# A change to a kernel

A Trainium2 kernel in raw Bass. Each change is traced through the code before it is run; then its result is given, and at the end why.

## The inputs

From the reference program:

~~~python
D_MODEL = 1024
BATCH = 1
SEQ = 512
DEPTH = 2
N_MIXERS = 2
N_META = 16
EXPAND = 2
E_POOL = EXPAND * D_MODEL
POOL_WINDOWS = (2, 4, 8, 16)
N_POOL_GROUPS = len(POOL_WINDOWS)
POOL_GROUP_DIM = E_POOL // N_POOL_GROUPS
E_HGRN = EXPAND * D_MODEL
HGRN_HEAD_DIM = 128
N_HGRN_HEADS = E_HGRN // HGRN_HEAD_DIM
CHUNK = 64
PAD_FRONT = (-N_META) % CHUNK
N_POOL_LAYERS = (DEPTH + 1) // 2
N_HGRN_LAYERS = DEPTH // 2
EPS = 1e-6
N_Q_HEADS = 8
N_KV_HEADS = 2
HEAD_DIM = 64
ATTN_WIDTH = N_Q_HEADS * HEAD_DIM
KV_WIDTH = N_KV_HEADS * HEAD_DIM
WINDOW = 128
ATTN_BLOCK = 128
GMLP_GROUPS = 4
GMLP_GROUP_DIM = 128
GMLP_WIDTH = GMLP_GROUPS * GMLP_GROUP_DIM
CHUNK_2 = 128
SPLITS = (ATTN_WIDTH, KV_WIDTH, KV_WIDTH, ATTN_WIDTH,
          GMLP_WIDTH, GMLP_WIDTH, GMLP_WIDTH, D_MODEL, D_MODEL)
IN_WIDTH = sum(SPLITS)
ALPHA = (2 * DEPTH) ** 0.25
BETA = (8 * DEPTH) ** -0.25
LN_EPS = 1e-5
_drawn_inputs = setup_inputs
def setup_inputs(seed=0):
    out = dict(first_inputs(seed))
    for name, value in second_inputs(seed + 1).items():
        if name != "x":
            out[name + "_2"] = value
    return out
def setup_inputs(seed=0):
    import zlib
    import numpy as np
    out = dict(_drawn_inputs(seed))
    spreads = {}
    factors = {'b_in_2': 8.0,
     'attn_sinks_2': 200.0,
     'gmlp_ln_g_2': 53.878,
     'gmlp_ln_b_2': 50.789,
     'w_spatial_2': 3.029,
     'b_spatial_2': 53.983,
     'b_out_2': 2.807,
     'w_branch_attn_2': 4.01}
    for name, (base, spread) in spreads.items():
        noise = np.random.default_rng([zlib.crc32(name.encode()), seed]).standard_normal(out[name].shape)
        drawn = base * np.exp(spread * noise) if base else spread * noise
        out[name] = __import__('jax').numpy.asarray(drawn.astype(out[name].dtype))
    for name, factor in factors.items():
        out[name] = (out[name] * factor).astype(out[name].dtype)
    return out
~~~

## The kernel

This version passes the check below. Parts that the changes do not touch are left out, as marked.

~~~python
from contextlib import ExitStack
import concourse.bass as bass
from concourse import mybir
F32 = mybir.dt.float32
F32R = mybir.dt.float32r
I32 = mybir.dt.int32
ALU = mybir.AluOpType
ACT = mybir.ActivationFunctionType
AX_X = mybir.AxisListType.X
P = 128
D = 1024
KT = D // P
META = 16
SEQ = 512
# ... lines 15 to 21 left out
CH = SEQ // P
# ... lines 23 to 90 left out
def program(nc, a, out):
    with ExitStack() as ctx:
        def sb(name, shape, dt=F32, where=ctx):
            return where.enter_context(nc.sbuf_tensor(name, shape, dt))
        def sem(name):
            return ctx.enter_context(nc.semaphore(name))
        acc = [ctx.enter_context(nc.psum_tensor(f"acc{s}", [P, 2, 512], F32)) for s in range(2)]
        aux = ctx.enter_context(nc.psum_tensor("aux", [P, 2, 512], F32))
        aux2 = ctx.enter_context(nc.psum_tensor("aux2", [P, 2, 512], F32))
# ... lines 100 to 116 left out
        ident = sb("ident", [P, P])
# ... lines 118 to 121 left out
        sq = [sqs[:, s, :] for s in range(2)]
        rstd = sb("rstd", [P, T])
        xns = sb("xns", [P, 2, T])
        xn = [xns[:, s, :] for s in range(2)]
# ... lines 126 to 151 left out
        with ExitStack() as in_b:
            fb, kb, gb = [], [], []
            q_second = sb("q_second", [P, 3, SEQ], where=in_b)
            for p in range(2):
                if p:
                    q_first = sb("q_first", [P, 3, SEQ], where=in_b)
                for bufs, name, w in ((fb, "fb", T), (kb, "kb", T), (gb, "gb", SEQ)):
# ... lines 159 to 163 left out
                    bufs.append([sb(f"{name}{p}{x}", [P, w], where=in_b) for x in range(2)])
# ... lines 165 to 179 left out
            kt = [sq[x][:, 0:SEQ - P].rearrange("p (c d) -> p c d", c=CH - 1) for x in range(2)]
            ktm = [sb(f"ktm{x}", [P, P], where=in_b) for x in range(2)]
            st = [sb(f"st{x}", [P, CH, P], where=in_b) for x in range(2)]
            og = [sq[x][:, 0:SEQ] for x in range(2)]
# ... lines 184 to 195 left out
        nd = sb("nd", [P, 2 * P], where=in_c)
# ... lines 197 to 205 left out
        sb("y_place", [P, PAD_C], where=in_c)
        with ExitStack() as before_g:
            ws = sb("ws", [P, 4, P], where=before_g)
# ... lines 209 to 215 stand in the diff
            qs_a = sb("qs_a", [P, 4, SEQ], F32R, where=made_from)
            za = sb("za", [P, 4, SEQ], where=made_from)
            ug = sb("ug", [P, 4, SEQ], where=made_from)
            zg = sb("zg", [P, 4, SEQ], where=made_from)
        yah = sb("yah", [P, 4, SEQ], F32R, where=in_c)
        yal = sb("yal", [P, 4, SEQ], F32R, where=in_c)
        ygh = sb("ygh", [P, 4, SEQ], F32R, where=in_c)
        ygl = sb("ygl", [P, 4, SEQ], F32R, where=in_c)
        with ExitStack() as before_m:
            kf = sb("kf", [P, SEQ], where=before_m)
            vf = sb("vf", [P, SEQ], where=before_m)
# ... lines 227 to 238 stand in the diff
        junk = sqs[:, :, :].rearrange("p s t -> p (s t)")[:, 0:D]
        def tokens_only(x):
            return x[:, :, :].rearrange("p k t -> p (k t)")[:, META:META + KT * SEQ].rearrange("p (k t) -> p k t", k=KT)
# ... lines 242 to 253 left out
        c_landed, mask_landed = sem("c_landed"), sem("mask_landed")
# ... lines 255 to 277 left out
        lc_landed, ws_full, ws_ready = sem("lc_landed"), sem("ws_full"), sem("ws_ready")
        sigc_ready = sem("sigc_ready")
        qs_high, qs_low = sem("qs_high"), sem("qs_low")
        kc_high, kc_low = sem("kc_high"), sem("kc_low")
        vn_step = sem("vn_step")
# ... lines 283 to 289 stand in the diff
        mix_full, yg_step = sem("mix_full"), sem("yg_step")
        yghi_ready, yglo_ready = sem("yghi_ready"), sem("yglo_ready")
        m_ready, mhi_ready, mlo_ready = sem("m_ready"), sem("mhi_ready"), sem("mlo_ready")
# ... lines 293 to 298 left out
        x_ready, xt_full, xthi_ready, xtlo_ready = (sem("x_ready"), sem("xt_full"), sem("xthi_ready"),
                                                    sem("xtlo_ready"))
        gb_landed, out_sent = sem("gb_landed"), sem("out_sent")
        passed = {"sp": sem("passed_sp"), "pool": sem("passed_pool"), "dve": sem("passed_dve")}
        def wait_apart(eng, name, *waits):
            for s, v in waits:
                eng.wait_ge(s, v)
            eng.sem_inc(passed[name], 1)
# ... lines 307 to 314 left out
        def split_hi(act, kind, m, landed, freed):
            act.wait_ge(raw_landed[(m // 2) % RAW], landed)
            if freed is not None:
                act.wait_ge(lin_done, freed)
            act.activation(piece(whi, kind, m), raw_view(kind, m), ACT.Copy).then_inc(hi_ready, 1)
        def split_lo(dve, kind, m, before):
            dve.wait_ge(hi_ready, before + m + 1)
            dve.tensor_tensor(piece(wlo, kind, m), raw_view(kind, m), piece(whi, kind, m),
                              ALU.subtract).then_inc(lo_ready, 1)
        def products(pe, dst, stat, mov, first, last):
            pe.matmul(dst, stat[0], mov[0], start=first, stop=False)
            pe.matmul(dst, stat[0], mov[1], start=False, stop=False)
            return pe.matmul(dst, stat[1], mov[0], start=False, stop=last)
        def unit(pe, slot, kind, m, half, K, rhs, tokens, k_wait=None, mid=None, late=None):
            hi, lo = piece(whi, kind, m), piece(wlo, kind, m)
            cols = slice(128 * half, 128 * half + 128)
            parts = [(0, 0 if rhs is of_xc else META, SEQ)] if tokens == SEQ else [(0, 0, TH), (1, TH, TH)]
            for n, (bank, t0, w) in enumerate(parts):
                for k in range(K):
                    if n == 0 and k_wait is not None:
# ... lines 335 to 337 left out
                    if mid is not None and k == K // 2 - 1 and tokens == SEQ:
                        mid()
                    if late is not None and n == 1 and k == K // 2 - 1:
                        late()
                if mid is not None and n == 0 and tokens == T:
# ... lines 343 to 350 left out
        def weighted_hi(act, v, k, wcol):
            act.activation(xhi[:, k, :], h[:, k, :], ACT.Copy, scale=vec1[:, wcol + k:wcol + k + 1])\
               .then_inc(xhi_ready, 1)
        def weighted_lo(dve, v, k, wcol):
            dve.wait_ge(xhi_ready, 8 * v + k + 1)
            dve.scalar_tensor_tensor(out=xlo[:, k, :], in0=h[:, k, :], scalar=vec1[:, wcol + k:wcol + k + 1],
                                     in1=xhi[:, k, :], op0=ALU.mult, op1=ALU.subtract).then_inc(xlo_ready, 1)
# ... lines 358 to 367 left out
        def x_turned(k):
            return (aux, aux2)[k % 4 // 2][:, k % 2, :]
# ... lines 370 to 421 left out
        def first_products(pe, par, x):
            l0 = first_at(par, x)
            both = qall[x][:, l0:l0 + 2, :]
            for c, n in [(c, n) for c in range(CH) for n in range(4)]:
                rows = slice(32 * n, 32 * n + 32)
# ... lines 427 to 430 left out
        def level_products(pe, level, par, x):
# ... lines 432 to 437 left out
            for c, n in [(c, n) for c in range(CH) for n in range(4)] if level <= MASKED else []:
                rows = slice(32 * n, 32 * n + 32)
# ... lines 440 to 516 left out
        def b_vector_step(dve, s, pair, par, z=(zhib, zlob)):
            def scores_read(level, x):
# ... lines 519 to 532 left out
                elif level > MASKED:
                    for n in range(64 // m):
                        rows = slice(2 * m * n, 2 * m * n + m)
# ... lines 536 to 576 left out
            elif s == S_KV:
                for x in range(2):
# ... lines 579 to 583 left out
                    dve.tensor_copy(st[x][:, 0, :], aux2[:, x, 0:P]).then_inc(st_ready, 1)
# ... lines 585 to 596 left out
            elif s == S_ON:
                for x in range(2):
# ... lines 599 to 604 left out
                    if par:
                        done = dve.scalar_tensor_tensor(out=og[x][:, :], in0=aux2[:, x, :], scalar=weight,
                                                        in1=gb[par][x][:, :], op0=ALU.mult, op1=ALU.mult)
                    for q in range(0 if par else 4):
                        rows = turned_rows[:, SEQ * x + P * q:SEQ * x + P * q + P].rearrange("p (c i) -> p c i", c=CH)
                        done = dve.scalar_tensor_tensor(out=by_chunks(og[x][:, :])[:, :, q, :], in0=rows, scalar=weight,
# ... lines 611 to 613 left out
                for x in range(2):
                    dve.wait_ge(zbhi_ready, 2 * pair + x + 1)
                    at = 2 * par + x
                    dve.tensor_tensor(z[1][:, at, :], og[x][:, :], z[0][:, at, :], ALU.subtract)\
                       .then_inc(zblo_ready, 1)
        def outputs_blocks(dve, pair):
            for x in range(2):
                dve.wait_ge(on_ready, 1 + 2 * pair + x + 1)
                dve.transpose(st[x].rearrange("p c d -> p (c d)").rearrange("p (b c i) -> p c b i", b=4, c=CH),
                              by_chunks(xn[x][:, 0:SEQ])).then_inc(ot_blocks, 1)
        def b_scalar_step(act, s, pair, par, z=(zhib, zlob)):
            if 1 <= s < GROUPS:
                g = s - 1
                m = 2 ** (2 * g + 1)
                for x in range(2):
                    act.wait_ge(q_step, q_after(pair, 2 * g + 1, x))
                    act.activation(first_halves(q_of(2 * g + 3, par, x), m), first_halves(q_of(2 * g + 2, par, x), m),
                                   ACT.Copy).then_inc(q_copied, 1)
                lo = 0 if m < META else META
                for x in range(2):
                    act.wait_ge(k_step, k_after(pair, 2 * g + 1, x))
                    act.activation(second_halves(k_of(2 * g + 3, par, x)[:, lo:T], m),
                                   second_halves(k_of(2 * g + 2, par, x)[:, lo:T], m), ACT.Copy)\
                       .then_inc(k_copied, 1)
            elif s == S_KT:
                for x in range(2):
                    act.wait_ge(kt_full, 2 * pair + x + 1)
                    act.activation(kt[x][:, :, :], aux[:, x, 0:3 * P].rearrange("p (c d) -> p c d", c=3),
                                   ACT.Copy).then_inc(kt_ready, 1)
                    act.activation(ktm[x][0:META, :], aux[0:META, x, 3 * P:4 * P], ACT.Copy).then_inc(kt_ready, 1)
            elif s == S_O:
                for x in range(2):
                    act.wait_ge(o_full, 2 * pair + x + 1)
                    for c in range(CH):
                        done = act.activation(sq[x][:, P * c:P * c + P], aux[:, x, P * c:P * c + P],
# ... lines 649 to 653 left out
                for x in range(2):
                    for c in range(CH):
                        r = CH * x + c
                        done = act.activation(xn[x][:, P * c:P * c + P], aux[:, x, P * c:P * c + P], ACT.Copy,
                                              scale=om[:, 24 + r:25 + r])
                    done.then_inc(on_ready, 1)
            elif s == S_ON:
                for x in range(2):
                    act.wait_ge(zb_ready, 1 + 2 * pair + x + 1)
                    act.activation(z[0][:, 2 * par + x, :], og[x][:, :], ACT.Copy).then_inc(zbhi_ready, 1)
        def pair_units(i, part):
            if part == "first":
# ... lines 666 to 670 left out
        def pair_half(part, i):
            if part == "first":
                return UB // 2
            if part == "last":
                return U7 // 2
            return UB // 2 + (4 if part == "odd" else 8) + (B_STEPS // 2) * i
# ... lines 677 to 682 stand in the diff
        for entry in C_PLAN:
            stage, index, kind, m, half, u = entry
            if kind == "vg":
# ... lines 686 to 701 left out
        def c_slots():
            att = 0
            order = []
            for entry in C_PLAN:
                stage, index, kind, m, half, u = entry
# ... lines 707 to 718 stand in the diff
                        side.append(("mix", index))
                    order.append((entry, q, side))
            return order
# ... lines 722 to 744 left out
        def _(sp):
            def const(dst, src):
                sp.dma_start(dst, src).then_inc(const_landed, 16)
            def x_part(rows, cols, landed):
                sp.dma_start(xt[:, rows.start // P:rows.stop // P, cols],
                             a["x"][0][rows, cols].rearrange("(c p) n -> p c n", p=P)).then_inc(landed, 16)
# ... lines 751 to 754 left out
            sp.dma_start(ident[:, :], a["c_ident"]).then_inc(first_landed, 16)
# ... lines 756 to 837 left out
            for i in range(DEPTH):
# ... lines 839 to 855 left out
                for n, (kind, src) in enumerate(chunks):
                    N = C_PIECES // 2 * i + n
                    if n == len(chunks) - 2:
                        sp.wait_ge(yalo_ready, 4 * i + 4)
# ... lines 860 to 872 left out
        def _(pool):
# ... lines 874 to 877 left out
            for k in range(1, KT):
# ... lines 879 to 881 left out
                pool.tensor_tensor(xn[0], sq[0] if k == 1 else xn[0], sq[k % 2], ALU.add).then_inc(sq_summed, 1)
# ... lines 883 to 919 left out
            pool.dma_start(nd[:, :], a["c_nd"]).then_inc(c_landed, 16)
            pool.dma_start(causal[:, :], a["c_causal"]).then_inc(c_landed, 16)
# ... lines 922 to 925 left out
        def _(pe):
# ... lines 927 to 940 left out
            def first_rows():
                pe.wait_ge(first_landed, 32)
                pe.transpose(acc[0][:, 0, NW0:FNW], rows1[NW0:FNW, :], ident[NW0:FNW, NW0:FNW]).then_inc(vec_full, 1)
# ... lines 944 to 948 left out
            def vectors():
                pe.wait_ge(const_landed, 16 * 6)
                pe.wait_ge(rstd_first, 2)
                pe.transpose(aux2[:, 0, 0:N_V1], rows1[:, :], ident[0:N_V1, 0:N_V1]).then_inc(vec_full, 1)
                pe.transpose(aux2[:, 1, 0:N_V2], rows2[:, :], ident[0:N_V2, 0:N_V2]).then_inc(vec_full, 1)
# ... lines 954 to 1063 left out
            def b_pair(i, part, process):
                pair, u0, p0 = pair_units(i, part)
                slot = 0
                def side():
# ... lines 1068 to 1071 left out
                for j, (what, x) in enumerate(PAIR_UNITS):
                    pe.wait_ge(acc_done[x], pair_half(part, i) + j // 2)
                    pe.wait_ge(lo_ready, p0 + j + 1 + CREDIT)
                    first = part == "first" and j == 0
                    unit(pe, x, "k8", j, 0, KT, of_x, T if what in "fi" else SEQ,
                         (lambda k: pe.wait_ge(xlo_ready, KT + k + 1)) if first else None, side,
# ... lines 1078 to 1086 left out
            b_pair(None, "first", None)
# ... lines 1088 to 1096 left out
            def g2_part(c, j):
# ... lines 1098 to 1100 left out
                for n in range(4):
                    pe.matmul(dst[:, P * n:P * n + P], h[:, 4 * j + n, META + P * c:META + P * c + P],
                              ident[:, :], start=(n == 0), stop=False, is_transpose=True)
# ... lines 1104 to 1116 left out
            def g3_part(dst, c, j, tiles, first, last):
                for k in tiles:
# ... lines 1119 to 1123 left out
                    mm = products(pe, dst[:, j, :], (zh[:, P * c:P * c + P], zl[:, P * c:P * c + P]),
                                  (hi[:, k % 2, :], lo[:, k % 2, :]), first and k == tiles[0],
# ... lines 1126 to 1140 left out
            def turn(b, c):
                pe.wait_ge(x_ready, 4 * b + c + 1)
                pe.wait_ge(xtlo_ready, 4 * b + c)
                dst = aux2
                for k in range(KT):
                    mm = pe.transpose(dst[:, k // 4, P * (k % 4):P * (k % 4) + P],
                                      xr[:, c, P * k:P * k + P], ident[:, :])
# ... lines 1148 to 1160 left out
            for j in range(2):
                g3_part(acc[1], 3, j, (0, 1, 2, 3), True, True)
                if j == 0:
# ... lines 1164 to 1172 stand in the diff
                        for x in range(2):
# ... lines 1174 to 1187 stand in the diff
                    lo = 0 if b else P
                    keys = slice(P * (b - 1) + lo, P * (b + 1))
                    for x in range(2):
                        q = qs[2 * p + x][:, P * b:P * b + P]
# ... lines 1192 to 1207 stand in the diff
                    for c in range(CH):
                        mm = pe.transpose(aux2[:, 0, P * c:P * c + P], vf[:, P * c:P * c + P], ident[:, :])
                    mm.then_inc(vtc_full, 1)
                elif what == "ws":
                    pe.wait_ge(lc_landed, 96 * i + 96)
                    for g in range(4):
# ... lines 1214 to 1221 stand in the diff
                    pe.wait_ge(yg_step, 1 + 12 * i + max(3 * n - 2, 0))
                    for c in range(CH):
                        mm = pe.matmul(aux[:, 1, P * c:P * c + P], vn[:, c, P * n:P * n + P], wst[:, n, :],
# ... lines 1225 to 1271 left out
            def wo_second(i, c):
                if c >= 2:
                    pe.wait_ge(y1_ready, 4 * i + c - 1)
                if i == DEPTH - 1 and c == CH - 1:
                    for dst, cols in ((aux[:, 1, 0:LAST], slice(0, LAST)), (aux2[:, 0, 0:512 - LAST], slice(LAST, 512))):
# ... lines 1277 to 1300 left out
            for i in range(DEPTH):
# ... lines 1302 to 1306 left out
                for (stage, index, kind, m, half, u), q, side in C_ORDER:
# ... lines 1308 to 1323 left out
                    else:
                        k_wait = None
                        if stage in ("bra", "brg"):
                            y, ready = ((yah, yal), yalo_ready) if stage == "bra" else ((ygh, ygl), yglo_ready)
# ... lines 1328 to 1333 left out
                    for what, n in side:
                        side_tensor(i, what, n)
                wo_first(i)
                for c in range(CH):
# ... lines 1338 to 1344 stand in the diff
            act.dma_start(mt[:, :], a["meta_tokens"]).then_inc(meta_landed, 16)
            act.dma_start(raw[0][:, 0:512].rearrange("p (k n) -> p k n", n=256), w_in_a[:, 0:2, 0:256])\
               .then_inc(first_half, 16)
            act.dma_start(xt[:, 0:2, 2 * P:4 * P], a["x"][0][0:2 * P, 2 * P:4 * P].rearrange("(c p) n -> p c n", p=P))\
               .then_inc(x_landed[1], 16)
            def row_squares(half, tiles):
                cols = slice(4 * P * half, 4 * P * half + 4 * P)
                act.wait_ge(x_landed[2 * half + 1], 16 if half else 32)
                for c in tiles:
                    if half and c < 2:
                        act.wait_ge(sx_ready, c + 1)
                    place = xsq[:, c, :] if c < 2 else (xn if half else sq)[c - 2][:, 0:4 * P]
                    act.activation(place, xt[:, c, cols], ACT.Square, accum_out=ss[:, c, half:half + 1])\
                       .then_inc(sx_ready, 1)
            def x_high(k):
                act.wait_ge(xt_turned, k + 1)
                act.activation(xhi[:, k, META:T], x_turned(k), ACT.Copy,
                               scale=vec1[:, NW0 + k:NW0 + k + 1]).then_inc(xhi_ready, 1)
            def half_hi(m):
                act.activation(piece(whi, "k8", m)[:, 0:4, :], raw_view("k8", m)[:, 0:4, :], ACT.Copy)\
                   .then_inc(half_high, 1)
            def rest_hi(m):
                act.activation(piece(whi, "k8", m)[:, 4:KT, :], raw_view("k8", m)[:, 4:KT, :], ACT.Copy)\
# ... lines 1368 to 1374 left out
            act.activation(xhi[:, :, 0:META], meta_w, ACT.Copy).then_inc(meta_high, 1)
# ... lines 1376 to 1398 left out
            act.activation(rstd[:, META:T], aux2[:, 0, :], ACT.Copy).then_inc(rstd_first, 1)
            act.activation(rstd[:, 0:META], aux2[:, 1, 0:META], ACT.Copy).then_inc(rstd_first, 1)
# ... lines 1401 to 1407 left out
            def u_hi(G, n):
                act.wait_ge(win_step, 1 + WIN_AT[G] + (G + 3) * (n + 1))
                act.activation(uhi[:, n, :], pu[n % 2][:, :], ACT.Copy).then_inc(uhi_ready, 1)
            for i in range(A_ITERS):
                for u, (gg, stage, n, kind, m, half) in enumerate(A_PLAN):
# ... lines 1413 to 1422 left out
                    if stage == "grp":
                        act.wait_ge(acc_done[slot], UA // 2 + (A_UNITS // 2) * i + u // 2 + 1)
                        act.activation(zhia[:, n, :], pz[slot][:, :], ACT.Copy).then_inc(zahi_ready, 1)
# ... lines 1426 to 1430 left out
                    if stage == "out" and G == NG - 1:
# ... lines 1432 to 1435 left out
                        act.activation(sq[n % 2][:, :], h[:, n, :], ACT.Square).then_inc(sq_ready, 1)
# ... lines 1437 to 1439 left out
            def b_pair(i, part, process, after):
# ... lines 1441 to 1443 left out
                def side():
# ... lines 1445 to 1504 left out
            b_pair(None, "first", None, "k8")
# ... lines 1506 to 1513 left out
            def last_norm_scalar():
                pair = 2 * NG - 1
                for x in range(2):
                    act.wait_ge(o_full, 2 * pair + x + 1)
                    for c in range(CH):
                        done = act.activation(sq[x][:, P * c:P * c + P], aux[:, x, P * c:P * c + P],
# ... lines 1520 to 1525 left out
                for c in range(CH):
                    done = act.activation(xn[1][:, P * c:P * c + P], aux[:, 1, P * c:P * c + P], ACT.Copy,
                                          scale=om[:, 24 + CH + c:25 + CH + c])
                done.then_inc(on_second, 1)
            for s in range(STEPS):
# ... lines 1531 to 1534 left out
                if s in (1, 2):
                    c = 1 + s
                    act.wait_ge(ht_full, c - 1)
                    act.activation(xr[:, c, :].rearrange("p (j n) -> p j n", j=2), acc[c % 2][:, :, :],
                                   ACT.Copy).then_inc(acc_done[c % 2], 1)
# ... lines 1540 to 1551 left out
            def turned_hi(b, c):
                act.wait_ge(xt_full, 4 * b + c + 1)
                src = aux2
                act.activation(xch[:, :, P * c:P * c + P],
                               src[:, :, :].rearrange("p j (k t) -> p (j k) t", t=P), ACT.Copy)\
# ... lines 1557 to 1579 left out
            deviation(0, 3)
            c_split_hi(3)
            turned_hi(0, 2)
# ... lines 1583 to 1612 stand in the diff
                act.wait_ge(lin_done, c_base(i))
                act.dma_start(brow[:, :], a["b_out_2"][i:i + 1, :].to_broadcast([P, D])).then_inc(brow_landed, 16)
                def rows(dst, src):
                    act.dma_start(dst, src).then_inc(lc_landed, 16)
                def row(name, w):
                    return a[name][i:i + 1, :].to_broadcast([P, w])
                rows(ws[:, :, :], a["w_spatial_2"].rearrange("l g t s -> t (l g) s")[:, 4 * i:4 * i + 4, :])
                rows(bvg[:, :], a["b_in_2"][i:i + 1, P * COL2["vg"]:P * COL2["vg"] + 512]
                     .to_broadcast([P, 512]))
                rows(gvg[:, :], row("gmlp_ln_g_2", 512))
                rows(bevg[:, :], row("gmlp_ln_b_2", 512))
                rows(bsp[:, :, :].rearrange("p g t -> p (g t)"),
                     a["b_spatial_2"].rearrange("l g t -> l (g t)")[i:i + 1, :].to_broadcast([P, 512]))
                rows(sinks[:, :], row("attn_sinks_2", 8))
                for (stage, index, kind, m, half, u), q, side in C_ORDER:
# ... lines 1628 to 1633 left out
                    if stage == "q":
# ... lines 1635 to 1639 left out
                        for x in range(2):
                            own = slice(HD * x, HD * x + HD)
                            act.activation(qs[2 * n + x][own, :], qf[n % 2][own, :], ACT.Copy).then_inc(qs_high, 1)
                    elif stage in ("k", "v"):
                        act.activation((kf if stage == "k" else vf)[:, :], psum, ACT.Identity, bias=b)\
                           .then_inc(acc_done[slot], 1)
                        if stage == "k":
                            act.wait_ge(acc_done[slot], c_done(i, u))
                            for kv in range(2):
                                for x in range(2):
                                    act.activation(kch[kv][HD * x:HD * x + HD, :],
                                                   kf[HD * kv:HD * kv + HD, :], ACT.Copy).then_inc(kc_high, 1)
                    elif stage in ("za", "zg"):
                        act.activation(sgc[slot][:, :], psum, ACT.Sigmoid, bias=b).then_inc(sigc_ready, 1)
                    elif stage == "u":
                        act.activation(ug[:, n, :], psum, ACT.Gelu, bias=b).then_inc(acc_done[slot], 1)
                    elif stage in ("ga", "gg"):
# ... lines 1657 to 1667 left out
                    for what, s in side:
                        if what == "att":
                            att_scalar(i, s, vn_gelu if stage == "vg" and q == 3 else None)
                        elif what == "vtc":
                            act.wait_ge(vtc_full, i + 1)
                            act.activation(vtc[:, :, :], aux2[:, 0, :].rearrange("p (c d) -> p c d", c=CH),
                                           ACT.Copy).then_inc(vtc_ready, 1)
                        elif what == "mix":
                            act.wait_ge(yg_step, 1 + 12 * i + 3 * s + 3)
                            act.activation(ygh[:, s, :], xn[s % 2][:, 0:SEQ], ACT.Copy).then_inc(yghi_ready, 1)
# ... lines 1678 to 1680 left out
                    if stage == "brg":
                        act.wait_ge(m_ready, 8 * i + index + 1)
                        act.activation(mhi[:, index, :], gac[:, n, :], ACT.Copy).then_inc(mhi_ready, 1)
# ... lines 1684 to 1708 left out
        def _(dve):
            for counted in (zb_ready, asc_ready, ya_ready, yg_step, k_ready, win_step,
                            qg_ready, qg_ready):
                dve.sem_inc(counted, 1)
            dve.sem_inc(lo_ready, CREDIT)
# ... lines 1714 to 1723 left out
            def x_low(k):
                dve.wait_ge(xhi_ready, k + 1)
                dve.scalar_tensor_tensor(out=xlo[:, k, META:T], in0=x_turned(k),
                                         scalar=vec1[:, NW0 + k:NW0 + k + 1], in1=xhi[:, k, META:T],
                                         op0=ALU.mult, op1=ALU.subtract).then_inc(xlo_ready, 1)
            def half_lo(m):
                dve.wait_ge(half_high, m + 1)
                dve.tensor_tensor(piece(wlo, "k8", m)[:, 0:4, :], raw_view("k8", m)[:, 0:4, :],
                                  piece(whi, "k8", m)[:, 0:4, :], ALU.subtract).then_inc(half_low, 1)
            def rest_lo(m):
                dve.wait_ge(hi_ready, m + 1)
                dve.tensor_tensor(piece(wlo, "k8", m)[:, 4:KT, :], raw_view("k8", m)[:, 4:KT, :],
                                  piece(whi, "k8", m)[:, 4:KT, :], ALU.subtract).then_inc(lo_ready, 1)
            x_low(0)
            dve.wait_ge(meta_high, 1)
            dve.tensor_tensor(xlo[:, :, 0:META], meta_w, xhi[:, :, 0:META], ALU.subtract).then_inc(meta_high, 1)
# ... lines 1740 to 1773 left out
            def bounds_first():
# ... lines 1775 to 1781 left out
                dve.tensor_tensor(lbt[:, 1, :], l0, lbt[:, 0, :], ALU.subtract).then_inc(lb_step, 1)
                dve.tensor_tensor(lbt[:, 2, :], l1, lbt[:, 0, :], ALU.subtract).then_inc(lb_step, 1)
            def bounds_last():
# ... lines 1785 to 1794 left out
                dve.tensor_tensor(lb[:, :], lbt[:, 2, :], lbt[:, 0, :], ALU.subtract).then_inc(lb_step, 1)
# ... lines 1796 to 1811 left out
            for i in range(A_ITERS):
                for u, (gg, stage, n, kind, m, half) in enumerate(A_PLAN):
# ... lines 1814 to 1883 left out
                    if i == 0 and u == 4:
                        dve.wait_ge(vec_full, 3)
                        dve.tensor_copy(vec1[:, FNW:N_V1], aux2[:, 0, FNW:N_V1]).then_inc(vec_ready, 1)
                        dve.tensor_copy(vec2[:, :], aux2[:, 1, 0:N_V2]).then_inc(vec_ready, 1)
# ... lines 1888 to 1891 left out
            def b_pair(i, part, process, after, hold=False):
# ... lines 1893 to 1895 left out
                def side():
# ... lines 1897 to 1957 left out
            def split_lo_at(p0, m, kind):
                dve.wait_ge(hi_ready, p0 + m + 1)
                dve.tensor_tensor(piece(wlo, kind, m), raw_view(kind, m), piece(whi, kind, m),
                                  ALU.subtract).then_inc(lo_ready, 1)
# ... lines 1962 to 2010 left out
            def turned_lo(b, c):
                dve.wait_ge(xthi_ready, 4 * b + c + 1)
                src = aux2
                dve.tensor_tensor(xcl[:, :, P * c:P * c + P],
                                  src[:, :, :].rearrange("p j (k t) -> p (j k) t", t=P),
                                  xch[:, :, P * c:P * c + P], ALU.subtract).then_inc(xtlo_ready, 1)
# ... lines 2017 to 2081 left out
            def y_second(i, c, held=False):
# ... lines 2083 to 2090 left out
                if i == DEPTH - 1 and c == CH - 1:
                    for half in range(2):
                        cols = slice(512 * half, 512 * half + 512)
                        dve.scalar_tensor_tensor(out=xr[:, c, cols], in0=xr[:, c, cols], scalar=lnst[:, c, 12:13],
                                                 in1=lng[:, cols], op0=ALU.subtract, op1=ALU.mult)\
# ... lines 2096 to 2102 left out
                dve.scalar_tensor_tensor(out=xr[:, c, :], in0=xr[:, c, :], scalar=lnst[:, c, 12:13], in1=lng,
                                         op0=ALU.subtract, op1=ALU.mult).then_inc(xg_ready, 1)
# ... lines 2105 to 2127 left out
            def q_low(i, n):
                for x in range(2):
# ... lines 2130 to 2132 left out
                    dve.tensor_tensor(head[other, :], qf[n % 2][own, :], head[own, :], ALU.subtract)\
                       .then_inc(qs_low, 1)
            def k_low(i):
                dve.wait_ge(kc_high, 4 * i + 4)
                for kv in range(2):
                    own = slice(HD * kv, HD * kv + HD)
                    for x in range(2):
                        dve.tensor_tensor(kcl[kv][HD * x:HD * x + HD, :], kf[own, :], kch[kv][own, :],
                                          ALU.subtract).then_inc(kc_low, 1)
            def att_vector(i, s):
                base = 16 * i
                if 1 <= s < len(ATT) + 1:
                    t = s - 1
                    lo, z = (0 if ATT[t][1] else P), t % 2
                    dve.wait_ge(aexp, 2 * (base + t) + 2)
                    dve.reciprocal(sm[z][:, 2, :], sm[z][:, 1, :]).then_inc(aprob, 1)
                    dve.wait_ge(aprob, 3 * (base + t) + 1)
                    for x in range(2):
                        dve.tensor_scalar(pr[z][:, x, lo:2 * P], pr[z][:, x, lo:2 * P], sm[z][:, 2, x:x + 1], None,
                                          ALU.mult).then_inc(aprob, 1)
                if s < len(ATT):
# ... lines 2154 to 2159 stand in the diff
                    for x in range(2):
                        dve.scalar_tensor_tensor(out=sc[z][:, x, lo:2 * P], in0=nd[:, lo:], scalar=SLOPES[2 * p + x],
                                                 in1=aux[:, x, lo:2 * P],
                                                 op0=ALU.mult, op1=ALU.add).then_inc(asc_ready, 1)
# ... lines 2164 to 2180 stand in the diff
                dve.wait_ge(mix_full, 4 * i + g + 1)
                dve.tensor_tensor(y.rearrange("p (c t) -> p c t", c=CH),
                                  aux[:, 1, :].rearrange("p (c t) -> p c t", c=CH),
# ... lines 2184 to 2189 left out
                dve.tensor_tensor(ygl[:, g, :], y, ygh[:, g, :], ALU.subtract).then_inc(yglo_ready, 1)
# ... lines 2191 to 2204 left out
            def vg_affine(i, c):
# ... lines 2206 to 2208 left out
                dve.scalar_tensor_tensor(out=v, in0=v, scalar=vgst[:, c, 6:7], in1=gvg[:, :],
                                         op0=ALU.subtract, op1=ALU.mult).then_inc(vgn, 1)
# ... lines 2211 to 2213 left out
            def merged_low(i, index):
                dve.wait_ge(mhi_ready, 8 * i + index + 1)
                dve.tensor_tensor(mlo[:, index, :], gac[:, index % 4, :], mhi[:, index, :], ALU.subtract)\
# ... lines 2217 to 2222 left out
            for i in range(DEPTH):
                for (stage, index, kind, m, half, u), q, side in C_ORDER:
# ... lines 2225 to 2227 left out
                    if stage in ("za", "zg"):
                        dve.wait_ge(sigc_ready, 8 * i + (4 if stage == "zg" else 0) + n + 1)
                        dve.scalar_tensor_tensor(out=(za if stage == "za" else zg)[:, n, :], in0=psum,
# ... lines 2231 to 2233 left out
                    elif stage == "vg" and q == 3:
                        dve.wait_ge(lin_done, step)
                        dve.wait_ge(lc_landed, 96 * i + 96)
# ... lines 2237 to 2239 left out
                    elif stage == "bra":
                        dve.wait_ge(lin_done, step)
                        dve.tensor_tensor(gac[:, n, :], psum, gac[:, n, :], ALU.mult).then_inc(acc_done[slot], 1)
                    elif stage == "ga" and index == 4:
                        merged_low(i, 3)
                    elif stage == "brg":
# ... lines 2246 to 2250 left out
                    elif stage in ("k", "v"):
# ... lines 2252 to 2255 left out
                    for what, s in side:
                        if what == "att":
# ... lines 2258 to 2269 left out
                    for what, s in side:
                        if what == "att":
                            att_vector_out(i, s)
                        elif what == "ws":
                            dve.wait_ge(c_landed, 32)
                            dve.wait_ge(ws_full, i + 1)
                            dve.tensor_tensor(wst[:, :, :], aux2[:, 1, :].rearrange("p (g t) -> p g t", g=4),
                                              causal[:, None, :].to_broadcast([P, 4, P]), ALU.mult)\
                               .then_inc(ws_ready, 1)
# ... lines 2279 to 2332 left out
    nd = np.where((dist >= 0) & (dist < P), -dist, -1e30)
# ... lines 2334 to 2351 left out
~~~

## The check

Each version is built for the chip and then run in the instruction-level simulator with its race detector on. The run must end, and the outputs must be finite and agree with the reference within bounds. A version can fail by a data race, a semaphore race, a deadlock, NaN or inf, wrong values, a read of memory that it has not written, or a refusal by the build. The simulator fills memory that was never written with NaN and refuses most reads of bytes that still belong to an earlier tile.

## Change 1, to the kernel above

~~~diff
--- before.py
+++ after.py
@@ -209,7 +209,7 @@
             qs_b = sb("qs_b", [P, 4, SEQ], F32R, where=before_g)
             with ExitStack() as in_rows:
                 brow = sb("brow", [P, D], where=in_rows)
-            pt_more = [sb(f"pt{s}", [P, 4, P], where=before_g) for s in (2, 3)]
+            pt_second = sb("pt_second", [P, 2, 4, 4, 32], where=before_g)
         gac = sb("gac", [P, 4, SEQ], where=in_c)
         ggc = sb("ggc", [P, 4, SEQ], where=in_c)
         with ExitStack() as made_from:
@@ -227,12 +227,15 @@
             vtc = sb("vtc", [P, CH, P], where=before_m)
             sc = [sb(f"sc{s}", [P, 2, 2 * P + 1], where=before_m) for s in range(2)]
             pr = [sb(f"pr{s}", [P, 2, 2 * P + 1], where=before_m) for s in range(2)]
-            pt = [sb(f"pt{s}", [P, 4, P], where=before_m) for s in range(2)] + pt_more
+            pt_first = sb("pt_first", [P, 2, 4, 4, 32], where=before_m)
+            pt_pairs = [pt_first, pt_second]
+            pt = [pt_pairs[t // 2][:, t % 2, :, :, :] for t in range(4)]
             sgc = [xn[0][:, 0:SEQ], rstd[:, 0:SEQ]]
         with ExitStack() as after_m:
             mlo = sb("mlo", [P, KT, SEQ], F32R, where=after_m)
         in_c.close()
         qs = [(qs_a, qs_b)[n // 4][:, n % 4, :] for n in range(8)]
+        pb = [rows[:, 0:SEQ].rearrange("p (b n j) -> p b n j", b=4, n=4) for rows in (sq[1], xn[1], kf)]
         qf = [s[:, :, :].rearrange("p x k -> p (x k)")[:, 0:SEQ] for s in sc]
         lng = sqs[:, :, :].rearrange("p s t -> p (s t)")[:, 0:D]
         lnb = xns[:, :, :].rearrange("p s t -> p (s t)")[:, 0:D]
@@ -283,7 +286,9 @@
         vtc_full, vtc_ready = sem("vtc_full"), sem("vtc_ready")
         asc_full, asc_ready, arow = sem("asc_full"), sem("asc_ready"), sem("arow")
         aexp, aprob, sink_ready = sem("aexp"), sem("aprob"), sem("sink_ready")
-        apt_full, apt_ready, ao_full = sem("apt_full"), sem("apt_ready"), sem("ao_full")
+        pb_ready, pb_sent = sem("pb_ready"), [sem(f"pb_sent{n}") for n in range(3)]
+        pt_landed = sem("pt_landed")
+        ao_full = sem("ao_full")
         ya_ready, yahi_ready, yalo_ready = sem("ya_ready"), sem("yahi_ready"), sem("yalo_ready")
         vgb_ready, vgg_ready, vgn, vgr_ready = (sem("vgb_ready"), sem("vgg_ready"), sem("vgn"),
                                                 sem("vgr_ready"))
@@ -677,6 +682,9 @@
         def c_base(i):
             return LC + C_STEPS * i
         ATT = [(p, b) for p in range(4) for b in range(CH)]
+        VALUES_AT = {10: 0, 14: 1, 17: 2, 19: 3}
+        BACK_AT = {4: 0, 6: 1, 10: 2, 11: 3, 14: 4, 15: 5, 17: 6, 18: 7}
+        p_turn = nc.dram_tensor("p_turn", (32, len(ATT), 4, SEQ), F32).ap()
         STEP_OF = {}
         FREED = {}
         n_steps = 0
@@ -707,12 +715,13 @@
                 for q in range(4 if kind == "vg" else 1):
                     side = []
                     if stage == "za" and index == 0:
-                        side.append(("vtc", 0))
-                        side.append(("ws", 0))
+                        pass
                     elif att < len(ATT) and stage in ("za", "u", "vg", "zg", "ga", "gg"):
                         side.append(("att", att))
+                        if att == 6:
+                            side += [("vtc", 0), ("ws", 0)]
                         att += 1
-                    elif att < len(ATT) + 3 and att >= len(ATT):
+                    elif att <= max(VALUES_AT) and att >= len(ATT):
                         side.append(("att", att))
                         att += 1
                     if stage in ("gg",) and index < 4:
@@ -1164,9 +1173,10 @@
                     turn(0, 1)
             def att_tensor(i, s):
                 base = 16 * i
-                for t in range(s - 6, s - 2) if s >= 6 and s % 4 == 2 else ():
+                for t in range(4 * VALUES_AT[s], 4 * VALUES_AT[s] + 4) if s in VALUES_AT else ():
                     p, b = ATT[t]
-                    pe.wait_ge(apt_ready, 1 + base + t + 1)
+                    if b == 0:
+                        pe.wait_ge(pt_landed, 32 * (base + t + 4))
                     if b == 0:
                         pe.wait_ge(ya_ready, 1 + 4 * i + p)
                     for kb_ in range(0 if b else 1, 2):
@@ -1174,14 +1184,13 @@
                             kv = (2 * p + x) // 4
                             mm = pe.matmul(aux2[HD * x:HD * x + HD, 1, P * b:P * b + P],
                                            vtc[:, b - 1 + kb_, HD * kv:HD * kv + HD],
-                                           pt[t % 4][:, 2 * x + kb_, :],
+                                           pt[t % 4][:, :, 2 * x + kb_, :],
                                            start=(kb_ == (0 if b else 1)), stop=(kb_ == 1))
                     mm.then_inc(ao_full, 1)
                 if s < len(ATT):
                     p, b = ATT[s]
                     if s == 0:
                         pe.wait_ge(kc_low, 4 * i + 4)
-                        pe.wait_ge(ws_ready, i + 1)
                     if b == 0:
                         pe.wait_ge(qs_low, 8 * i + 2 * p + 2)
                     pe.wait_ge(asc_ready, 1 + 2 * (base + s))
@@ -1192,16 +1201,6 @@
                         pe.matmul(aux[:, x, lo:2 * P], q, kch[p // 2][:, keys], start=True, stop=False)
                         mm = pe.matmul(aux[:, x, lo:2 * P], q, kcl[p // 2][:, keys], start=False, stop=True)
                     mm.then_inc(asc_full, 1)
-                if 2 <= s < len(ATT) + 2:
-                    t = s - 2
-                    b = ATT[t][1]
-                    pe.wait_ge(aprob, 3 * (base + t) + 3)
-                    pe.wait_ge(apt_ready, 1 + base + t)
-                    for x in range(2):
-                        for kb_ in range(0 if b else 1, 2):
-                            mm = pe.transpose(aux2[:, 0, P * (2 * x + kb_):P * (2 * x + kb_ + 1)],
-                                              pr[t % 2][:, x, P * kb_:P * kb_ + P], ident[:, :])
-                    mm.then_inc(apt_full, 1)
             def side_tensor(i, what, n):
                 if what == "vtc":
                     pe.wait_ge(acc_done[1], c_done(i, 5))
@@ -1214,8 +1213,9 @@
                         mm = pe.transpose(aux2[:, 1, P * g:P * g + P], ws[:, g, :], ident[:, :])
                     mm.then_inc(ws_full, 1)
                 elif what == "att":
-                    if n == 0:
+                    if n == min(VALUES_AT):
                         pe.wait_ge(vtc_ready, i + 1)
+                        pe.wait_ge(ws_ready, i + 1)
                     att_tensor(i, n)
                 else:
                     pe.wait_ge(vn_step, 4 * i + 4)
@@ -1338,7 +1338,6 @@
                     wo_second(i, c)
         @block.scalar
         def _(act):
-            act.sem_inc(apt_ready, 1)
             act.sem_inc(on_ready, 1)
             act.dma_start(xt[:, 0:2, 0:2 * P], a["x"][0][0:2 * P, 0:2 * P].rearrange("(c p) n -> p c n", p=P))\
                .then_inc(x_landed[0], 16)
@@ -1583,30 +1582,36 @@
             turned_hi(0, 3)
             def att_scalar(i, s, between=None):
                 base = 16 * i
+                if between is not None:
+                    between()
                 if 2 <= s < len(ATT) + 2:
-                    t = s - 2
-                    z, first = t % 2, (0 if ATT[t][1] else 1)
-                    act.wait_ge(apt_full, base + t + 1)
-                    if t >= 4:
-                        act.wait_ge(ao_full, base + t - 3)
+                    n = base + s - 2
+                    act.wait_ge(pb_ready, 2 * n + 2)
+                    act.dma_start(p_turn[:, s - 2, :, :].rearrange("p a n -> a p n"), pb[n % 3].rearrange("p b n j -> p (b n j)")).then_inc(pb_sent[n % 3], 16)
+                if s in BACK_AT:
+                    t = 2 * BACK_AT[s]
+                    for n in (base + t, base + t + 1):
+                        act.wait_ge(pb_sent[n % 3], 16 * (n // 3) + 16)
                     if t == 2:
                         act.wait_ge(res_ready, 4 * i + 4)
-                    act.activation(pt[t % 4][:, :, :].rearrange("p (x k) q -> p x k q", x=2)[:, :, first:, :],
-                                   aux2[:, 0, :].rearrange("p (x k q) -> p x k q", x=2, k=2)[:, :, first:, :],
-                                   ACT.Copy).then_inc(apt_ready, 1)
-                if between is not None:
-                    between()
+                    if base + t >= 4:
+                        act.wait_ge(ao_full, base + 4 * (t // 4))
+                    for b in range(4):
+                        act.dma_start(pt_pairs[t // 2 % 2][32 * b:32 * b + 32, :, :, :, :].rearrange("p t a n j -> p (t a) (n j)"),
+                                      p_turn[:, t:t + 2, :, P * b:P * b + P].rearrange("p t a n -> p (t a) n")).then_inc(pt_landed, 16)
                 if s < len(ATT):
                     lo, z = (0 if ATT[s][1] else P), s % 2
                     act.wait_ge(arow, base + s + 1)
+                    if i and s < 2:
+                        act.wait_ge(pb_ready, 2 * (base + s - 1))
                     for x in range(2):
                         act.activation(pr[z][:, x, lo:], sc[z][:, x, lo:], ACT.Exp,
                                        bias=sm[z][:, 0, x:x + 1], accum_out=sm[z][:, 1, x:x + 1])\
                            .then_inc(aexp, 1)
-                if s >= 3 and ATT[s - 3][1] == CH - 1:
-                    p = ATT[s - 3][0]
+                if s in VALUES_AT:
+                    p = VALUES_AT[s]
                     act.wait_ge(ya_ready, 1 + 4 * i + p + 1)
-                    act.activation(yah[:, p, :], sq[p % 2][:, 0:SEQ], ACT.Copy).then_inc(yahi_ready, 1)
+                    act.activation(yah[:, p, :], sq[0][:, 0:SEQ], ACT.Copy).then_inc(yahi_ready, 1)
             for i in range(DEPTH):
                 def bias(col):
                     return vec2[:, NIN2 * i + col:NIN2 * i + col + 1]
@@ -2154,6 +2159,8 @@
                     p, b = ATT[s]
                     lo, z = (0 if b else P), s % 2
                     if b < 2:
+                        if s == 0:
+                            dve.wait_ge(lc_landed, 96 * i + 96)
                         dve.tensor_copy(sc[z][:, :, 2 * P:2 * P + 1], sinks[:, 2 * p:2 * p + 2].unsqueeze(2))\
                            .then_inc(sink_ready, 1)
                     dve.wait_ge(asc_full, base + s + 1)
@@ -2164,17 +2171,31 @@
                     dve.wait_ge(asc_ready, 1 + 2 * (base + s) + 2)
                     dve.wait_ge(sink_ready, 8 * i + 2 * p + min(b, 1) + 1)
                     dve.tensor_reduce(sm[z][:, 0, :], sc[z][:, :, lo:], AX_X, ALU.max, negate=True).then_inc(arow, 1)
+                if 1 <= s < len(ATT) + 1:
+                    t = s - 1
+                    first, z = (0 if ATT[t][1] else 1), t % 2
+                    dve.wait_ge(aprob, 3 * (base + t) + 3)
+                    n = base + t
+                    if n >= 3:
+                        dve.wait_ge(pb_sent[n % 3], 16 * (n // 3))
+                    for x in range(2):
+                        dve.transpose(pb[n % 3][:, :, 2 * x + first:2 * x + 2, :].rearrange("p b k j -> p k b j"),
+                                      pr[z][:, x, P * first:2 * P].rearrange("p (k b j) -> p k b j", b=4, j=32))\
+                           .then_inc(pb_ready, 1)
             def att_gate(i, s):
-                if s >= 3 and ATT[s - 3][1] == CH - 1:
-                    p = ATT[s - 3][0]
-                    dve.wait_ge(ao_full, 16 * i + s - 2)
-                    dve.tensor_tensor(sq[p % 2][:, 0:SEQ], aux2[:, 1, :], za[:, p, :], ALU.mult)\
+                if s in VALUES_AT:
+                    p = VALUES_AT[s]
+                    dve.wait_ge(ao_full, 16 * i + 4 * p + 4)
+                    if 4 * i + p:
+                        dve.wait_ge(yahi_ready, 4 * i + p)
+                        dve.wait_ge(yalo_ready, 4 * i + p)
+                    dve.tensor_tensor(sq[0][:, 0:SEQ], aux2[:, 1, :], za[:, p, :], ALU.mult)\
                        .then_inc(ya_ready, 1)
             def att_vector_out(i, s):
-                if s >= 3 and ATT[s - 3][1] == CH - 1:
-                    p = ATT[s - 3][0]
+                if s in VALUES_AT:
+                    p = VALUES_AT[s]
                     dve.wait_ge(yahi_ready, 4 * i + p + 1)
-                    dve.tensor_tensor(yal[:, p, :], sq[p % 2][:, 0:SEQ], yah[:, p, :], ALU.subtract)\
+                    dve.tensor_tensor(yal[:, p, :], sq[0][:, 0:SEQ], yah[:, p, :], ALU.subtract)\
                        .then_inc(yalo_ready, 1)
             def mix_vector(i, g):
                 y, w0 = xn[g % 2][:, 0:SEQ], 12 * i + 3 * g
~~~

### Trace

1. The hunks in order.
- Allocation: `pt_more` becomes `pt_second` [P,2,4,4,32] in `before_g`, 4096 bytes as before. `pt_first` replaces two `pt` tiles in `before_m`. `pb` gives three views: `sq[1]`, `xn[1]`, `kf`.
- Semaphores: `apt_full` and `apt_ready` go. `pb_ready`, `pb_sent[3]` and `pt_landed` come.
- Plan: `VALUES_AT`, `BACK_AT` and DRAM `p_turn` are added. `vtc` and `ws` move from `za` 0 to the side list of att 6, and att steps reach 19.
- PE: values run at 10, 14, 17, 19 on `aux2` bank 1. The probability transposes go, and `ws_ready` moves from s=0 to s=10.
- ACT: store DMA, load DMAs, `between` earlier, `yah` from `sq[0]`.
- DVE: a `lc_landed` wait at s=0, block transposes into `pb`, the gate through `sq[0]`.

2. Does the two-step transpose place data rightly? DVE 32x32 blocks give `pb[32a+r, b, 2x+k, c]` = P[query 32a+c, key 128k+32b+r]. The store puts it at `p_turn[r, t, a, 128b+32(2x+k)+c]`. The load for b reads columns `P * b:P * b + P` into partitions 32b+r. So `pt[t % 4][:, :, 2 * x + kb_, :]` has the key on partitions and queries 32a+c in order, 4x32=128 columns. The index map is correct. The store pairs a [4,32,512] destination with a [128,512] source: equal element counts and the same order; the Trainium skill does not say whether the builder wants equal shapes.

3. For b=0, `first`=1, so the k=0 parts of `pb` are not written at n=0, 4, 8, 12. Does the store read unwritten bytes? n=0 uses `sq[1]`, n=4 `xn[1]`, n=8 `kf`. Phase B fills the first two (`act.activation(sq[x]...` and `act.activation(xn[x]...`), stage k fills `kf`. The values loop starts at `kb_`=1 for b=0, so the stale part is never multiplied.

4. `pb` slots. n=0 waits for nothing; n=3 waits `pb_sent[0]`>=16, the store of n=0. n=16 waits `pb_sent[1]`>=80, the stores of 1, 4, 7, 10, 13. One store per slot is in flight, because its issue needs `pb_ready` 2n+2, which follows that wait. The rule of one semaphore per in-flight slot is kept.

5. `pt_landed`. Each pair adds 4x16=64. Values 0 wait 32*4=128, both pairs issued at ACT steps 4 and 6. Pair 2 (s=10, t=4) waits `ao_full`>=4, which PE raises only after the 128. So no later DMA can fill the count. Values 1 need 256 (steps 10, 11), values 2 need 384 (14, 15), values 3 need 512 (17, 18). Layer 1 with t=0 waits `ao_full`>=16. The counts agree.

6. Can these wait in a cycle? ACT 10 waits on PE 10, which waits on the loads of ACT 4 and 6. ACT 4 waits on stores n=0 and 1, issued at ACT 2 and 3 after DVE steps 1 and 2. ACT 18 needs n=15, issued at 17. DVE at s writes n=s-1 and waits on a store issued at ACT s-2. Each chain points backwards.

7. Reuse of `pr`: ACT at s>=2 has waited `pb_ready` for n=s-2, and `if i and s < 2` covers layer 1: base+0 gives 2(base-1), exactly n=base-2. `p_turn` in layer 1: ACT 19 waited `ya_ready`, which follows `ao_full` 16, hence every load. `kf`: `k_low`, which waits `kc_high`, precedes on DVE and is proved to it by PE's `kc_low` wait and the `asc_full` behind it, and PE uses only `kch` and `kcl`.

8. PSUM. Without PE transposes, `aux2` bank 0 holds only `vtc`. Bank 1 holds `ws` and then values; PE at s=10 waits `ws_ready`, so the DVE read is over. `ya_ready` 1+4i+p guards each next p.

9. `pt_second` overlays `brow`: t=2 waits `res_ready`. `ggc` overlays it too, and the last values move from 18 to 19. `C_PLAN` is left out, so the stage at 19 is not known.

10. Now the waits that travelled with the moved `ws` block. Before, `side` at `za` 0 made DVE run, ahead of att 0:
`dve.wait_ge(c_landed, 32)`
`dve.wait_ge(ws_full, i + 1)`.
PE's `ws_full` followed `lc_landed`, and PE's s=0 waited `ws_ready`. Three facts were carried: the row loads landed (for `sinks`), `nd` landed, `causal` landed.

11. After the change, who proves each before its first read? `sinks` at s=0: the new `dve.wait_ge(lc_landed, 96 * i + 96)`. `causal` is read only in the ws branch, still behind `c_landed`. `nd` is read by DVE at s=0 of layer 0 in
`dve.scalar_tensor_tensor(out=sc[z][:, x, lo:2 * P], in0=nd[:, lo:], ...`.
The waits ahead of it are `lc_landed`, then `asc_full` 1. `nd` is filled by `pool.dma_start(nd[:, :], a["c_nd"]).then_inc(c_landed, 16)`.

12. Does one of those waits imply `c_landed`? `lc_landed` counts DMAs issued by ACT. `asc_full` comes from PE, which now waits on `kc_low`, `qs_low` and `asc_ready` there; `ws_ready`, which carried `c_landed` to it, is gone from s=0. None follows the pool DMA's completion. The DMA page says only the full increment proves landing. The printed `c_landed` wait on DVE now runs in the second side loop of att 6, after `nd` has been read for s=0 to 6. Whether left-out lines hold another wait on `c_landed` cannot be seen; the printed code has exactly one.

13. Would it instead be a read of unwritten memory? The DMA is issued by Pool long before in time, probably landing early, so values would likely be right. What is missing is the order, which the race detector checks.

14. Weighing: slot counts, the index map, `pr`, `pt` and PSUM reuse close. Open are the shape pairing of the store and the stage of step 19. The lost order between the `nd` load and DVE's first score step exists on every schedule the printed waits allow. The forecast is a data race on `nd`, met at attention step 0 of the first layer.

Verdict before the run: it fails with a data race (chance of passing: 27 in 100).

### Result

The version failed with a data race.

~~~text
RaceCondition: Single-core race (core 0)
READ(nd) without proper synchronization with prior op WRITE(nd) that updates c_landed to 16, but this READ only waited on c_landed >= 0. The prior op is SDMA packets on SWDGE queue 0 (qPoolDynamic) engines 0,1,2,3,4,5,6,7,8,9,10,11,12,13,14,15 (#0 on engine 0).
Prior Instruction I-767 :  PL DMACopy wait:S[x_ready]>=4 out=[dt.float32@nd_set:[[256, 128], [1, 256]]] in=[dt.float32@in_c_nd_set:[[256, 128], [1, 256]]] queue=qPoolDynamic mode=Copy oob_is_err=True cce_op=AluOpType.bypass single_packet=False ant_dge_precooked=False  update:S[c_landed]+=16
Current Instruction I-17070 : DVE TensorScalarPtr wait:S[asc_full]>=1 out=[dt.float32@sc0_set+128:[[514, 128], [1, 128]]] in=[dt.float32@nd_set+128:[[256, 128], [1, 128]], 0.5, dt.float32@aux_set+128:[[1024, 128], [1, 128]]] op0=AluOpType.mult reverse0=False op1=AluOpType.add reverse1=False apply_transpose=False is_tensor_scalar_addr=False is_scalar_tensor_tensor=True is_tensor_tensor_scan=False negate_second_output=False  update:S[asc_ready]++1
~~~

## Trying a fix

Steps 11 and 12 found this fault: I-17070, DVE's first score step, waits only for `asc_full` 1, with `c_landed` proved to 0, while I-767 still owes 16. Nd and causal share `c_landed`, so step 0 needs the full 32 before reading `nd`.

~~~diff
--- before.py
+++ after.py
@@ -2161,4 +2161,5 @@
                     if b < 2:
                         if s == 0:
+                            dve.wait_ge(c_landed, 32)
                             dve.wait_ge(lc_landed, 96 * i + 96)
                         dve.tensor_copy(sc[z][:, :, 2 * P:2 * P + 1], sinks[:, 2 * p:2 * p + 2].unsqueeze(2))\
~~~

The wait at s=0 puts both pool DMAs before every `nd` read on DVE, and in layer 1 it already holds. The pool waits only for `x_ready` 4, and the kernel before change 1 waited for the same count ahead of score step 0, so a deadlock is unlikely. The open risk is a hidden second race, chiefly `xn[1]`, shared by `pb` and `mix_vector`, whose order rests on the left-out `C_PLAN`. Chance of passing: 72 in 100.

The patched version passed the check.

The run confirms that the wait at s = 0 closes the race and that nothing behind it fails the check; the patched version was not run on a chip. The patch cures the fault and keeps the whole change. Step 0 now also waits for `causal`, since the two loads share a semaphore and no wait stands between them. The forecast's worry over `xn[1]` guessed at the left-out `C_PLAN`, and the check found no race there.

## Why change 1 failed

The DMA page of the Trainium skill gives the rule: only the full completion increment shows that data has landed. Before the change, the "ws" entry at `za` index 0 made DVE wait for both loads ahead of attention step 0, and PE's `ws_ready` wait carried the same fact. A chip has no other order here, so stale `nd` is possible. That the load lands early, as step 13 supposes, is a guess that no printed line shows.

The trace in hindsight. The forecast was right, by the true cause. Steps 10 to 12 decided it: they listed the waits that left with the "ws" block and followed `nd` to the one printed `c_landed` wait, now behind its first reads. Recounted numbers hold: 128, 256, 384 and 512 on `pt_landed`, and 80 on `pb_sent[1]` for n = 16. Step 2's doubt about the store's differing shapes is settled: the build accepts them, since the patched version passes. Step 9 rested on left-out lines for the stage at step 19; that `ggc` overlays `pt_second` follows from the printed allocations. The patched version keeps that layout, and the simulator found no fault there. Step 12 rested on unseen lines holding no other `c_landed` wait ahead of that read, which the message confirms.

To carry over. When a block of work is moved later in an engine's stream, list each semaphore wait inside it and check every access, on that engine or on one that it signals, that now comes ahead of the wait and relied on it for its order, not only those to the moved block's own operands. Here a wait written for `causal` also protected `nd`.
